# A change to a kernel

A Trainium2 kernel in raw Bass. Each change is traced through the code before it is run; then its result is given, and at the end why.

## The inputs

From the reference program:

~~~python
D_MODEL = 1024
BATCH = 1
SEQ = 256
DEPTH = 2
DEC_BATCH = 8
DEC_SEQ = 8
PAST_LEN = 256
PAGE_SIZE = 128
N_RET_LAYERS = DEPTH // 2
N_MOBA_LAYERS = DEPTH - N_RET_LAYERS
RET_HEADS = 4
RET_DK = D_MODEL // RET_HEADS
RET_DV = 2 * RET_DK
RET_VW = RET_HEADS * RET_DV
RET_CHUNK = 128
ROPE_BASE = 10000.0
MOBA_HEADS = 8
MOBA_HD = D_MODEL // MOBA_HEADS
MOBA_W = MOBA_HEADS * MOBA_HD
MOBA_BLOCK = 256
MOBA_TOPK = 3
MOBA_Q_BLOCK = 64
REL_BUCKETS = 32
REL_MAX_DIST = 128
EPS = 1e-6
kernel_name = "yoco_retention_moba_step"
_drawn_inputs = setup_inputs
def setup_inputs(seed: int = 0) -> dict:
    key = jax.random.key(seed)
    ks = jax.random.split(key, 20)
    n_pages = PAST_LEN // PAGE_SIZE
    n_used = DEC_BATCH * n_pages
    n_phys = n_used + n_used // 4
    def nrm(k, shape, scale):
        return jax.random.normal(k, shape, jnp.float32) * scale
    def gain(k, shape):
        return 1.0 + 0.02 * jax.random.normal(k, shape, jnp.float32)
    ret_in_w = 2 * RET_HEADS * RET_DK + 2 * RET_VW
    return {
        "x_prompt": nrm(ks[0], (BATCH, SEQ, D_MODEL), 1.0),
        "x_sample": nrm(ks[1], (DEC_BATCH, DEC_SEQ, D_MODEL), 1.0),
        "state_ret": nrm(ks[2], (N_RET_LAYERS, DEC_BATCH, RET_HEADS, RET_DK, RET_DV), RET_DK ** -0.5),
        "cache_k": nrm(ks[3], (n_phys, PAGE_SIZE, MOBA_HEADS, MOBA_HD), 1.0),
        "cache_v": nrm(ks[4], (n_phys, PAGE_SIZE, MOBA_HEADS, MOBA_HD), 1.0),
        "page_table": jax.random.permutation(ks[5], n_phys)[:n_used].reshape(DEC_BATCH, n_pages).astype(jnp.int32),
        "ret_norm_w": gain(ks[6], (N_RET_LAYERS, D_MODEL)),
        "ret_w_in": nrm(ks[7], (N_RET_LAYERS, D_MODEL, ret_in_w), D_MODEL ** -0.5),
        "ret_gn_w": gain(ks[8], (N_RET_LAYERS, RET_HEADS, RET_DV)),
        "ret_w_out": nrm(ks[9], (N_RET_LAYERS, RET_VW, D_MODEL), RET_VW ** -0.5),
        "kv_norm_w": gain(ks[10], (D_MODEL,)),
        "w_kv": nrm(ks[11], (D_MODEL, 2 * MOBA_W), D_MODEL ** -0.5),
        "k_norm_w": gain(ks[12], (MOBA_HD,)),
        "moba_norm_w": gain(ks[13], (N_MOBA_LAYERS, D_MODEL)),
        "moba_w_in": nrm(ks[14], (N_MOBA_LAYERS, D_MODEL, 2 * MOBA_W), D_MODEL ** -0.5),
        "q_norm_w": gain(ks[15], (N_MOBA_LAYERS, MOBA_HD)),
        "moba_w_out": nrm(ks[16], (N_MOBA_LAYERS, MOBA_W, D_MODEL), MOBA_W ** -0.5),
        "rel_bias": nrm(ks[17], (REL_BUCKETS, MOBA_HEADS), 0.5),
    }
def setup_inputs(seed=0):
    import zlib
    import numpy as np
    out = dict(_drawn_inputs(seed))
    spreads = {}
    factors = {'ret_gn_w': 5.472,
     'kv_norm_w': 2.907,
     'k_norm_w': 3.073,
     'moba_norm_w': 8.0,
     'q_norm_w': 8.0}
    for name, (base, spread) in spreads.items():
        noise = np.random.default_rng([zlib.crc32(name.encode()), seed]).standard_normal(out[name].shape)
        drawn = base * np.exp(spread * noise) if base else spread * noise
        out[name] = __import__('jax').numpy.asarray(drawn.astype(out[name].dtype))
    for name, factor in factors.items():
        out[name] = (out[name] * factor).astype(out[name].dtype)
    return out
~~~

## The kernel

This version passes the check below. Parts that the changes do not touch are left out, as marked.

~~~python
import math
from contextlib import ExitStack
import numpy as np
import concourse.bass as bass
from concourse import mybir
F32 = mybir.dt.float32
F32R = mybir.dt.float32r
I32 = mybir.dt.int32
ALU = mybir.AluOpType
ACT = mybir.ActivationFunctionType
AX = mybir.AxisListType
P = 128
D = 1024
KT = D // P
TP, TS = 256, 64
T = TP + TS
NSEQ, NEW = 8, 8
RH, DK, DV = 4, 256, 512
MH, HD = 8, 128
PAST, PAGE = 256, 128
NPG = PAST // PAGE
EPS = 1e-6
MASKED = -1e30
BUCKETS, MAX_DIST = 32, 128
# ... lines 25 to 31 stand in the diff
FIRST_K = (2, 3, 0, 1, 4, 5, 6, 7)
PAIRED = ("rv", "mk", "mv", "mo")
TILES = {"rq": 2, "rk": 2, "rv": 3, "rg": 2, "ro": 2, "mq": 2, "mk": 3, "mv": 3, "mg": 2, "mo": 3}
# ... lines 35 to 38 left out
C_KDP = C_QD + RH * TS
# ... lines 40 to 43 left out
def shape_constants():
# ... lines 45 to 49 left out
    scale = DK ** -0.5
# ... lines 51 to 60 left out
    for tile in range(2):
        tok = tile * P + np.arange(P)
        c[:, C_KDP + tile * RH:C_KDP + (tile + 1) * RH] = np.exp((TP - 1 - tok)[:, None] * lg[None, :]) * scale
    c[:TS, C_KDS:C_KDS + RH] = np.exp((NEW - 1 - t % NEW)[:, None] * lg[None, :]) * scale
# ... lines 65 to 72 left out
    bucket = np.where(dist < exact, dist, np.minimum(big, BUCKETS - 1))
    hot = (bucket[None, :] == np.arange(BUCKETS)[:, None])
# ... lines 75 to 82 stand in the diff
    return (3, 3, 3, 4, 3, 4)[n]
def tile_order(kind, a, b):
    return (2, 0, 1) if (kind, a, b) == ("mo", 1, 1) else tuple(range(TILES[kind]))
def make_schedule():
    chunks, steps, use, used = [], [], {}, [0] * 8
    def fill(bank, *key):
        use[(*key, bank)] = used[bank]
        used[bank] += 1
    tiles, tile_bank = [0], {}
    def chunk(kind, a, b, gaps):
        c = len(chunks)
        chunks.append((kind, a, b))
        steps.append(("CHUNK", c))
# ... lines 96 to 100 left out
        for i in tile_order(kind, a, b):
# ... lines 102 to 109 left out
            mid, end = gaps[i] if i < len(gaps) and isinstance(gaps[i], tuple) else ([], gaps[i] if i < len(gaps) else [])
            cut = size // 2 if mid else 0
            if mid:
                steps.append(("MM", c, i, at, 0, cut))
            if i in mids:
                steps.append(("WS", c + 1, mids[i]))
            for s in mid:
                add(*s)
            steps.append(("MM", c, i, at, cut, size))
            if whole == c:
                steps.append(("TILE", c, i, at))
            for s in end:
                add(*s)
        steps.append(("ENDCHUNK", c))
    banks = {"RP": (3,), "KT": (3, 4), "SC": (5,), "OP": (6, 7), "SF": (3, 4), "FX": (5,), "XC": (), "UP": (6, 7, 3, 4), "NA": (), "SS": (5,), "SR": (), "SG": (), "SM": (),
# ... lines 125 to 139 stand in the diff
            fill(xr_bank(s[1]), *s)
        if s == ("PV", 0):
            fill(7, "OSM")
        if s == ("NS",):
            fill(5, "NORM", 1)
        if s == ("QS", 0):
            fill(5, "QSS")
        steps.append(s)
# ... lines 148 to 165 left out
    for at, step in ((0, ("XC", 3, 0)), (0, ("XC", 3, 1)), (1, ("SH", 2)), (4, ("FX", 3)), (4, ("GNA", 3)), (5, ("SG", 3)),
                     (6, ("SS", 3)), (8, ("SR", 3)), (9, ("SM", 3)), (11, ("SH", 3)), (13, ("UP", 3, 0)), (16, ("UP", 3, 1)),
                     (19, ("UP", 3, 2)), (22, ("UP", 3, 3)), (24, ("US", 3))):
# ... lines 169 to 171 left out
    g[31].append(("NA", 0))
    g[29].append(("MB",))
# ... lines 174 to 179 left out
    mid = [[], [("RMS",), ("MP", 0), ("ME", 0)]] + [[("ME", n)] + ([("QS", 0)] if n == 5 else []) for n in range(1, MH - 1)]
    end = [[("NS",)]] + [[] for _ in range(MH - 1)]
    for kt in range(KT + 1):
        end[1 + (kt + 1) // 2].append(("NB", kt))
# ... lines 184 to 189 stand in the diff
    g = [[] for _ in range(30)]
# ... lines 191 to 204 stand in the diff
    g[29] += [("SD", 0), ("SD", 1)]
    g = halves(g)
    for c in range(4):
        chunk("mk", c // 2, c % 2, g[3 * c:3 * c + 3])
    chunk("mv", 0, 0, g[12:15])
    g = [[] for _ in range(34)]
    for n, at in enumerate((6, 6, 9, 9, 12, 12, 15, 15, 21, 21, 24, 24, 27, 27, 30, 30)):
        g[at].append(("PV", n))
    g[0].append(("SB", 0))
    g[1] += [("SB", 1), ("SA", 2)]
    g[2] += [("SA", 3), ("SD", 2)]
    g[3].append(("SD", 3))
# ... lines 217 to 219 left out
        for lag, kind in ((4, "A"), (7, "B"), (9, "C")):
# ... lines 221 to 224 left out
    for n, at in enumerate((27, 28, 30, 30, 31, 31)):
# ... lines 226 to 236 left out
def build(nc, a):
    chunks, steps, use = make_schedule()
    nchunks = len(chunks)
    ctx = ExitStack()
    with ctx:
        def sb(name, shape, dt=F32, stack=ctx):
            return stack.enter_context(nc.sbuf_tensor(name, shape, dt))
        def sem(name):
            return ctx.enter_context(nc.semaphore(name))
# ... lines 246 to 269 left out
        W_RET, W_KV, W_MOBA, W_GN, W_Q = 0, 8, 16, 24, 40
# ... lines 271 to 326 left out
        cache = mb("cache", [P, NCP, D])
        mkT = mb("mkT", [P, MH, T])
# ... lines 329 to 331 left out
        rows = mb("rows", [P, 3, 512])
        ktc = mb("ktc", [P, 2, MH, P])
        tb = mb("tb", [P, MH, TP])
        bs = mb("bs", [P, 2, PAST + NEW])
# ... lines 336 to 338 left out
        wide = mb("wide", [P, 16, P])
        slots = wide.ap().rearrange("p n (b x) -> p n b x", x=32)
        flat_ktc = ktc.ap().rearrange("p s h k -> p s (h k)")
        pp = flat_ktc[:, 0, 0:2 * (TP + P)].rearrange("p (s k) -> p s k", s=2)
        pt = flat_ktc[:, 1, 0:2 * (TP + P)].rearrange("p (s k) -> p s k", s=2)
        yf = flat_ktc[:, :, 2 * (TP + P):D]
# ... lines 345 to 350 stand in the diff
        q_rows = mvp[:, 1, 0:TP + P]
        ops = ps.ap().rearrange("p s t -> p (s t)")[:, 0:4 * P]
        yfs = wide.ap().rearrange("p n k -> p (n k)")[:, 0:4 * P].rearrange("p (h i) -> p h i", h=MH)
        key_sq = scr.ap().rearrange("p k t -> p (k t)")[:, 0:512]
        th = rows.ap().rearrange("p t e -> p (t e)").rearrange("p (s x) -> p s x", s=2)[:, :, 0:T]
        small = mb("small", [P, 48])
        knw = mb("knw", [P, HD])
# ... lines 358 to 360 left out
        kss = small[:, 36:44].rearrange("p (a b) -> p a b", a=2)
        moba.close()
        bank = [ctx.enter_context(nc.psum_tensor(f"bank{i}", [P, 512], F32)) for i in range(8)]
# ... lines 364 to 374 left out
        bank_read = [sem(f"bank_read{i}") for i in range(8)]
# ... lines 376 to 398 left out
        act_steps, dve_steps, pool_steps = sem("act_steps"), sem("dve_steps"), sem("pool_steps")
        table_loaded, knw_loaded, pages_loaded = sem("table_loaded"), sem("knw_loaded"), sem("pages_loaded")
        line_stored, lines_stored = sem("line_stored"), sem("lines_stored")
        bias_loaded, tb_loaded, bn_done = sem("bias_loaded"), sem("tb_loaded"), sem("bn_done")
        wide_cleared, pads_cleared = sem("wide_cleared"), sem("pads_cleared")
# ... lines 404 to 410 stand in the diff
        rows_stored, pair_half = sem("rows_stored"), sem("pair_half")
        sa_max, sa_exp, sa_done = sem("sa_max"), sem("sa_exp"), sem("sa_done")
# ... lines 413 to 418 left out
        class Steps:
            def __init__(self, eng, s):
                self.eng, self.s, self.n = eng, s, 0
            def __call__(self, ins):
                ins.then_inc(self.s, 1)
                self.n += 1
            def wait(self):
                self.eng.wait_ge(self.s, self.n)
        def await_free(pe, b, *key):
            if use[(*key, b)]:
                pe.wait_ge(bank_read[b], use[(*key, b)])
        def await_full(eng, b, *key):
            eng.wait_ge(bank_full[b], use[(*key, b)] + 1)
        def await_read(eng, b, *key):
            eng.wait_ge(bank_read[b], use[(*key, b)] + 1)
        def await_lo(eng, c, n):
            if c == 0 and n == 3:
# ... lines 436 to 455 stand in the diff
        lo_parts = [s for s in steps if s[0] in ("YB", "PG")]
# ... lines 457 to 460 left out
        def await_ret_over(eng):
            for s in range(RH * NSEQ - NST, RH * NSEQ):
                eng.wait_ge(st_stored[s % NST], 16 * (s // NST + 1))
            eng.wait_ge(fin_stored, 16 * RH)
            eng.wait_ge(y_lo_done, RH)
# ... lines 466 to 470 left out
        def y_parts(h):
            k0 = 4 * (h % 2)
            hi, lo = (ym_hi, ym_lo) if h < 2 else (xn_hi, xn_lo)
            return hi[:, k0:k0 + 4, 0:T], lo[:, k0:k0 + 4, :]
        def residual(n):
            return cache[0:TOK[n // 2][1], n // 2, 512 * (n % 2):512 * (n % 2) + 512]
        def up_bank(b, d):
            return (6, 7, 3, 4)[2 * (b % 2) + d]
        def tile_use(kind, i):
            c = [k for k, x in enumerate(chunks) if x[0] == kind and (kind not in PAIRED or x[2])][i // TILES[kind]]
            return next((s[3], *s[:3]) for s in steps if s[:3] == ("TILE", c, i % TILES[kind]))
        def await_chunk_used(eng, c):
            if chunks[c][0] in PAIRED and chunks[c][2] == 0:
                eng.wait_ge(pair_half, sum(x[0] in PAIRED and x[2] == 0 for x in chunks[0:c + 1]))
            else:
                await_full(eng, *next((s[3], *s[:3]) for s in steps if s[:3] == ("TILE", c, TILES[chunks[c][0]] - 1)))
        def chunk_source(c):
            kind, h, i = chunks[c]
            if kind in PAIRED:
                src, off = {"rv": (a["ret_w_in"][0], 2 * RH * DK), "mk": (a["w_kv"], 0), "mv": (a["w_kv"], D),
# ... lines 491 to 498 left out
            src, off = {"mq": (a["moba_w_in"][0], 0), "mg": (a["moba_w_in"][0], D)}[kind]
# ... lines 500 to 513 left out
        def _(sp):
# ... lines 515 to 519 left out
            def load_chunk(c):
# ... lines 521 to 525 left out
                to, src = chunk_view(w_raw, c, c % RAW), chunk_source(c)
                sp.dma_start(to, src).then_inc(w_loaded[c % RAW], 16)
# ... lines 528 to 545 left out
            def store_pair(pair):
                store_state(2 * pair)
# ... lines 548 to 566 stand in the diff
            sp.dma_start(st[:, 1, 0:D // 2], x_rows[1][:, 0:D // 2]).then_inc(x_loaded[1], 16)
            sp.dma_start(st[0:TS, 2, 0:D // 2], x_rows[2][:, 0:D // 2]).then_inc(x_loaded[2], 16)
            sp.dma_start(to[:, 2:4], src[:, 2:4]).then_inc(first_w_loaded, 16)
            sp.dma_start(st[:, 1, D // 2:D], x_rows[1][:, D // 2:D]).then_inc(x_rest[0], 16)
            sp.dma_start(st[0:TS, 2, D // 2:D], x_rows[2][:, D // 2:D]).then_inc(x_rest[1], 16)
            sp.dma_start(to[:, 0:2], src[:, 0:2]).then_inc(second_w_loaded, 16)
            sp.dma_start(to[:, 4:8], src[:, 4:8]).then_inc(w_loaded[0], 16)
# ... lines 574 to 580 left out
            for step in steps:
# ... lines 582 to 644 left out
                        sp.dma_start(a["ret_state_prompt"][0, 0, step[1]].rearrange("(k p) e -> p k e", p=P),
                                     fin[:, :, :]).then_inc(fin_stored, 16)
# ... lines 647 to 659 stand in the diff
                            r0 = 64 * (h % 2) + 32 * s + 16 * (h // 2 % 2)
                            sp.dma_start(bs[r0:r0 + 16, h // 4, :],
                                         bass.AP(scratch.tensor, h * LINE + FAR - PAST, [[0, 2], [skew, NEW], [1, PAST + NEW]]))\
# ... lines 663 to 670 stand in the diff
                            .then_inc(tb_loaded, 16)
# ... lines 672 to 678 stand in the diff
                elif kind == "PV" and 1 <= step[1] <= 16 - NCP:
                    load_page(15 + NCP + step[1])
                elif kind == "YA" and step[1] == 0:
                    for t in range(3):
                        await_read(sp, *tile_use("mv", 3 + t))
                    for t, (c0, m) in enumerate(TOK):
                        store(v_out[t], mvp[:, t, :] if t < 2 else mvs[0:TS, :])
                elif kind == "TILE" and chunks[step[1]][0] == "mo":
                    p, t = chunks[step[1]][1], step[2]
                    await_read(sp, *tile_use("mo", 3 * p + t))
                    sp.dma_start(y_out[t][:, 512 * p:512 * p + 512], rows[0:TOK[t][1], t, :]).then_inc(rows_stored, 16)
# ... lines 690 to 692 left out
            sp.wait_ge(rows_stored, 4 * 48)
            sp.wait_ge(stored, n_stored[0])
        @block.tensor
        def _(pe):
# ... lines 697 to 705 left out
            def project(step):
# ... lines 707 to 727 left out
                for pos in range(k0, k1):
# ... lines 729 to 753 left out
                    for n, (w, x) in enumerate(terms):
# ... lines 755 to 759 left out
                        if paired:
                            c0, m = TOK[i]
# ... lines 762 to 774 left out
            for step in steps:
# ... lines 776 to 876 left out
                elif kind == "UP":
# ... lines 878 to 883 left out
                    for q in range(4):
                        rows_at = slice(32 * q, 32 * q + 32)
# ... lines 886 to 892 left out
                elif kind == "SS":
                    pe.wait_ge(sq_sum_done, step[1] + 1)
                    await_free(pe, 5, *step)
                    close(pe.matmul(bank[5][:, 0:T], ones[:, :], scr[:, 4, :], start=True, stop=True), 5)
                elif kind == "BT":
                    pe.wait_ge(table_loaded, 32)
                    await_free(pe, 6, *step)
                    close(pe.matmul(bank[6][0:MH, 0:FAR + 1], relb[:, :], hot[:, :], start=True, stop=True), 6)
                elif kind == "QS":
                    g = step[1]
                    pe.wait_ge(q_sq_done, 4 * g + 4)
                    if g == 0:
                        pe.wait_ge(wide_cleared, 1)
                        await_free(pe, 5, "QSS")
# ... lines 907 to 914 left out
                elif kind == "QT":
                    await_read(pe, 5, "QSS")
                    await_free(pe, 7, *step)
                    for t in range(3):
# ... lines 919 to 930 stand in the diff
                            at = 32 * (2 * s + q % 2) - NEW * (q % 2)
# ... lines 932 to 950 stand in the diff
                        return pe.transpose(bank[6 + i][:, c0:c0 + P], rows[:, t, at:at + P], ident)
                    if c == 0:
                        pe.wait_ge(pads_cleared, 1)
                    for i in range(2):
                        await_free(pe, 6 + i, *step)
# ... lines 956 to 959 left out
                elif kind == "SN":
                    await_free(pe, 4, *step)
                    await_read(pe, 6, "KX", 3)
                    await_read(pe, 7, "KX", 3)
# ... lines 964 to 972 left out
                elif kind == "SB":
# ... lines 974 to 976 left out
                    await_free(pe, b, *step)
                    for pg in range(2):
                        pe.transpose(bank[b][:, P * pg:P * pg + P], scores_at(pair)[:, P * pg:P * pg + P], ident)
                    close(pe.transpose(bank[b][0:TS, PAST:PAST + P], scores_at(pair)[:, PAST:T], ident), b)
                elif kind == "PV":
                    m = step[1]
                    b, pg = m // 2, m % 2
                    if m == 0:
# ... lines 985 to 997 stand in the diff
                    pe.wait_ge(pads_cleared, 1)
                    await_read(pe, sb_bank(3), "SB", 3)
                    await_read(pe, *tile_use("mv", 5))
# ... lines 1001 to 1006 left out
                elif kind == "YT":
                    await_free(pe, 5, *step)
# ... lines 1009 to 1012 left out
                elif kind == "XR":
                    n = step[1]
                    b, (c0, m) = xr_bank(n), TOK[n // 2]
                    await_free(pe, b, *step)
# ... lines 1017 to 1019 left out
                elif kind == "A":
                    h = step[1]
                    if h == 0:
                        await_read(pe, 6, "KX", 3)
                        await_read(pe, 7, "KX", 3)
# ... lines 1025 to 1042 left out
        def _(act):
# ... lines 1044 to 1064 left out
            nk = 0
            for step in steps:
# ... lines 1067 to 1131 left out
                elif kind == "NORM":
                    def scaled(kt):
# ... lines 1134 to 1137 left out
                        src = xT[:, kt, :] if kt < 2 else bank[kt][:, 0:T]
                        act.activation(xn_hi[:, kt, 0:T], src, ACT.Copy,
                                       scale=wcols[:, W_RET + kt:W_RET + kt + 1]).then_inc(x_hi_done, 1)
# ... lines 1141 to 1166 left out
                elif kind == "TILE":
                    c, i, b = step[1:]
                    what, h, part = chunks[c]
                    if what in ("rq", "ro") and i == 1 and (what == "ro" or h) and part == 0 and (what == "rq" or h == 0):
                        last = h - 1 if what == "rq" else RH - 1
# ... lines 1172 to 1209 left out
                    elif what == "mk":
                        m = TOK[i][1]
                        src = bank[b]
                        if i == 2:
                            src = rows[:, i, :]
# ... lines 1215 to 1231 left out
                elif kind == "KT":
# ... lines 1233 to 1236 left out
                    for t in range(2):
                        ins = act.activation(kd[:, t, :], bank[3][:, DK * t:DK * t + DK], ACT.Copy,
                                             scale=cst[:, C_KDP + RH * t + h:C_KDP + RH * t + h + 1])
# ... lines 1240 to 1274 left out
                elif kind == "SF":
# ... lines 1276 to 1278 left out
                    for d in range(2):
                        await_full(act, 3 + d, *step)
                        act.activation(fin[:, d, :], bank[3 + d][:, :], ACT.Copy).then_inc(bank_read[3 + d], 1)
# ... lines 1282 to 1290 left out
                elif kind == "SH":
                    h = step[1]
                    act.wait_ge(y_done, h + 1)
                    if h == 2:
                        await_full(act, *tile_use("rg", 15))
                    act.activation(y_parts(h)[0], y_now(h), ACT.Copy).then_inc(y_hi_done, 1)
                elif kind == "MB":
                    await_ret_over(act)
                elif kind == "QR":
                    await_full(act, 5, "QSS")
                    act.activation(q_rows, bank[5][:, 0:TP + P], ACT.Copy).then_inc(bank_read[5], 1)
                elif kind == "QT":
# ... lines 1303 to 1305 left out
                        act.activation(roots[:, t], bank[7][:, P * t:P * t + P].rearrange("p (j m) -> p j m", m=32)[:, :, 0:2],
                                       ACT.Sqrt, bias=eps[:, 1:2])
# ... lines 1308 to 1314 stand in the diff
                    p = step[1]
                    act.wait_ge(sa_max, p + 1)
                    act.activation(scores_at(p), scores_at(p), ACT.Exp, bias=nmxs[:, p:p + 1],
                                   accum_out=dens[:, p:p + 1]).then_inc(sa_exp, 1)
                elif kind == "SB":
# ... lines 1320 to 1325 left out
                    if p == 2:
                        act.wait_ge(pv_done, 8)
                    act.activation(wide[:, 8 * (p % 2):8 * (p % 2) + 8, :].rearrange("p (x y) (s m k) -> p x (y s) m k", x=2, s=2, m=2)[:, :, :, :, 0:NEW],
                                   bank[b][:, 0:PAST].rearrange("p (y s x m t) -> p x (y s) m t", y=4, s=2, x=2, t=NEW), ACT.Copy)
                    act.activation(ptn[0:TS, p, :].rearrange("p (x y m) -> p x y m", x=2, y=4),
                                   bank[b][0:TS, PAST:PAST + P].rearrange("p (y x m) -> p x y m", x=2, y=4), ACT.Copy).then_inc(bank_read[b], 1)
                elif kind == "XR":
# ... lines 1333 to 1335 left out
                    act.wait_ge(pv_done, 13 + t)
                    act.activation(residual(n), bank[xr_bank(n)][0:m, :], ACT.Copy).then_inc(bank_read[xr_bank(n)], 1)
                elif kind == "YC":
                    await_full(act, 7, "OSM")
                    act.activation(ops, bank[7][:, :], ACT.Copy).then_inc(bank_read[7], 1)
                elif kind == "A":
                    h = step[1]
                    act.wait_ge(a_max, h + 1)
                    for n, cols in enumerate((slice(0, TP), slice(TP, TP + P))):
                        ins = act.activation(pp[:, h % 2, cols], pp[:, h % 2, cols], ACT.Exp, bias=nmx[:, h % 2, n:n + 1],
# ... lines 1346 to 1369 left out
        def _(dve):
# ... lines 1371 to 1401 left out
            nk = 0
            for step in steps:
# ... lines 1404 to 1406 left out
                elif kind == "NORM":
                    def scaled_lo(kt):
                        dve.wait_ge(x_hi_done, FIRST_K.index(kt) + 1)
                        src = xT[:, kt, :] if kt < 2 else bank[kt][:, 0:T]
# ... lines 1411 to 1433 left out
                elif kind == "ST" and step[1] == 0:
# ... lines 1435 to 1439 left out
                    for t, (c0, m) in enumerate(TOK):
                        ins = dve.tensor_scalar(diag[0:m, t, 0:m], ident[0:m, 0:m], rms[0:m, t:t + 1], None, ALU.mult)
# ... lines 1442 to 1475 left out
                elif kind == "TILE":
# ... lines 1477 to 1484 left out
                    elif what in ("rq", "rk"):
# ... lines 1486 to 1491 left out
                        dve.tensor_tensor(raw_qk[:, qk, i, :], bank[b][:, 0:T], rin[:, :], ALU.mult).then_inc(bank_read[b], 1)
                    elif what == "rg":
# ... lines 1494 to 1498 left out
                        dve.tensor_tensor(gs[:, 2 * part + i, :], bank[b][:, 0:T], rin[:, :], ALU.mult).then_inc(bank_read[b], 1)
# ... lines 1500 to 1506 left out
                    elif what == "mg":
                        await_full(dve, b, *step[:3])
                        dve.tensor_tensor(scr[:, 2 * h + i, :], bank[b][:, 0:T], rsb[:, :], ALU.mult).then_inc(bank_read[b], 1)
                    elif what == "mk":
# ... lines 1511 to 1535 stand in the diff
                        dve.wait_ge(half_done, n_half[0] + 1)
                        done(dve.tensor_tensor(rows[0:TS, i, :], rows[0:TS, i, :], residual(4 + h), ALU.add))
                        done.wait()
                        upper_half(rows[0:TS, i, :], b).then_inc(bank_read[b], 1)
                    elif what == "mo":
                        n = 2 * i + h
                        await_read(dve, xr_bank(n), "XR", n)
                        await_full(dve, b, *step[:3])
                        dve.wait_ge(rows_stored, 48 * (2 + h))
                        dve.tensor_tensor(rows[:, i, :], bank[b][:, :], residual(n), ALU.add).then_inc(bank_read[b], 1)
                elif kind == "SC":
# ... lines 1547 to 1554 left out
                    dve.tensor_tensor(sT[:, :], bank[5][:, 0:TP], dt[:, :], ALU.mult).then_inc(sT_done, 1)
# ... lines 1556 to 1558 left out
                    for g in range(2):
# ... lines 1560 to 1562 left out
                        ins = dve.tensor_tensor(s2_at[:, :, NEW * g:NEW * g + NEW], raw.rearrange("p (j t) -> p j t", j=4),
# ... lines 1564 to 1584 left out
                elif kind == "FX":
                    await_full(dve, 5, *step)
                    for g in range(2):
                        new = scr[:, 0:4, TP + TS // 2 * g:TP + TS // 2 * g + TS // 2].rearrange("p e (j t) -> p e j t", j=4)
                        out = bank[5][:, :].rearrange("p (e j x) -> p e j x", e=4, j=4)
                        ins = dve.tensor_copy(new, out[:, :, :, NEW * g:NEW * g + NEW])
# ... lines 1591 to 1612 left out
                elif kind == "SG":
# ... lines 1614 to 1616 left out
                    for e in range(4):
                        w = wcols[:, W_GN + 4 * h + e:W_GN + 4 * h + e + 1]
                        ins = dve.scalar_tensor_tensor(scr[:, e, :], scr[:, e, :], w, gs[:, e, :], ALU.mult, ALU.mult)
                    ins.then_inc(gated_done, 1)
                elif kind == "SM":
# ... lines 1622 to 1627 left out
                    if step[1] < RH - 1:
                        await_read(dve, *tile_use("rv", 3 * step[1] + 5))
# ... lines 1630 to 1638 left out
                elif kind == "BT":
                    await_full(dve, 6, *step)
                    done(dve.memset(line[:, :], MASKED))
                    done.wait()
                    dve.tensor_copy(line[:, 0:FAR + 1], bank[6][0:MH, 0:FAR + 1]).then_inc(bank_read[6], 1)
                elif kind == "QT":
                    await_read(dve, 7, *step)
                    done(dve.reciprocal(rsq[:, :], rsq[:, :]))
# ... lines 1647 to 1656 stand in the diff
                elif kind == "SE":
                    half = step[1]
                    dve.wait_ge(bias_loaded, 32 * MH)
                    for b in PS_BANKS:
                        await_full(dve, b, "PS", half)
                    for x in range(2):
                        for u in range(2):
                            b, p = PS_BANKS[2 * u + x], 2 * half + u
                            to = scores_at(p)[:, 0:PAST]
                            dve.scalar_tensor_tensor(to, bank[b][:, 0:PAST], rsq[:, 16 + p:17 + p], to if x else bs[:, u, 0:PAST],
                                                     ALU.mult, ALU.add).then_inc(bank_read[b], 1)
                        if x == 0:
                            await_read(dve, PS_BANKS[0], "PS", half)
                            await_read(dve, PS_BANKS[2], "PS", half)
                elif kind == "SA":
# ... lines 1672 to 1676 left out
                    ins = dve.scalar_tensor_tensor(scores_at(p)[:, PAST:T], bank[4][:, TS * p:TS * p + TS], r, bn[:, p, :],
                                                   ALU.mult, ALU.add)
                    if p == 3:
                        ins.then_inc(bank_read[4], 1)
# ... lines 1681 to 1728 left out
                elif kind == "PG":
# ... lines 1730 to 1732 left out
                    for n in range(2):
                        at = slice(32 * n, 32 * n + 32)
                        ins = dve.scalar_tensor_tensor(yfs[:, hs, at], bank[5][:, TP * n:TP * n + TP].rearrange("p (h m) -> p h m", h=MH)[:, hs, :],
# ... lines 1736 to 1741 left out
        def _(pool):
# ... lines 1743 to 1753 left out
            def spread_queries(h):
                g, x = h // 2, h // 2 % 2
                pool.wait_ge(q_done, h + 1)
                for e in range(4):
                    done.wait()
                    ins = pool.tensor_copy(slots[32 * g:32 * g + 32, 8 * (h % 2) + 2 * e:8 * (h % 2) + 2 * e + 2, :, 16 * x:16 * x + NEW],
# ... lines 1760 to 1767 left out
            for step in steps:
                kind = step[0]
                if kind == "TILE" and chunks[step[1]][0] in ("rq", "rk") and step[2] == 1:
# ... lines 1771 to 1790 left out
                    ins = pool.tensor_tensor(dst[:, 1, :], x1, x2, ALU.add)
                    ins.then_inc(rot_done, 1)
                    pool.wait_ge(rot_done, 2 * h + qk + 1)
                elif kind == "KT":
# ... lines 1795 to 1799 left out
                    for d in range(2):
                        ins = pool.tensor_tensor(qz_at(d), qT[:, d, TP:T].rearrange("p (g j t) -> p g j t", g=2, j=4), dec,
                                                 ALU.mult)
                    ins.then_inc(qz_done, 1)
# ... lines 1804 to 1810 left out
                elif kind == "MB":
                    await_ret_over(pool)
                    done(pool.memset(pick[:, :], 0.0))
                    done.wait()
                    pool.memset(pick[:, 1:2], 1.0)
                    pool.memset(wide[:, :, :], 0.0).then_inc(wide_cleared, 1)
                    pool.wait_ge(wide_cleared, 1)
                    pool.memset(mvs[TS:P, :], 0.0)
                    pool.memset(rows[TS:P, 2, :], 0.0)
                    pool.memset(ptn[TS:P, :, :], 0.0).then_inc(pads_cleared, 1)
                    pool.wait_ge(pads_cleared, 1)
# ... lines 1822 to 1829 stand in the diff
                            pool.wait_ge(wide_reset, 1)
                        pool.memset(slots[32 * g:32 * g + 32, :, :, 16:16 + NEW], 0.0).then_inc(wide_reset, 1)
                elif kind == "ME":
# ... lines 1833 to 1841 left out
                    done.wait()
                    for u in range(4):
                        at = TS // 2 * (u // 2)
                        ins = pool.tensor_tensor(bn[:, u, at:at + TS // 2].rearrange("p (b t) -> p b t", b=4),
# ... lines 1846 to 1848 left out
                    ins.then_inc(bn_done, 1)
# ... lines 1850 to 1868 left out
~~~

## The check

Each version is built for the chip and then run in the instruction-level simulator with its race detector on. The run must end, and the outputs must be finite and agree with the reference within bounds. A version can fail by a data race, a semaphore race, a deadlock, NaN or inf, wrong values, a read of memory that it has not written, or a refusal by the build. The simulator fills memory that was never written with NaN and refuses most reads of bytes that still belong to an earlier tile.

## Change 1, to the kernel above

~~~diff
--- before.py
+++ after.py
@@ -25,7 +25,7 @@
 CW = 2048
 RAW = 3
 NST = 8
-NCP = 4
+NCP, NSLOT = 4, 6
 FAR = PAST + NEW - 1
 LINE = 392
 TOK = [(0, P), (P, P), (TP, TS)]
@@ -75,8 +75,12 @@
     return c.astype(np.float32), eye.astype(np.float32), hot.astype(np.float32)
 PS_BANKS = (3, 4, 5, 6)
 def key_page(n):
-    q, s, pg = n // 4, n % 4 // 2, n % 2
+    q, pg, s = n // 4, n // 2 % 2, n % 2
     return NPG * (4 * (q // 2) + 2 * s + q % 2) + pg
+def page_slot(n):
+    return n if n < NSLOT else (n - 2) % NCP
+def page_count(n):
+    return sum(64 if m < 16 else 16 for m in range(n + 1) if page_slot(m) == page_slot(n))
 def sb_bank(pair):
     return (6, 3, 5, 5)[pair]
 def xr_bank(n):
@@ -125,15 +129,15 @@
              "GNA": (), "US": (), "SH": (), "BT": (6,), "NORM": (7,), "QS": (), "QSS": (7,), "QR": (), "KP": (), "KS": (),
              "KX": (6, 7), "SN": (4,), "MB": (), "SE": (), "SA": (), "SD": (), "SB": (), "PV": (), "YC": (), "YT": (5,), "PG": (), "YA": (), "YB": (),
              "A": (3,), "B": (4,), "C": (6,), "W": (), "SQ": (), "NS": (), "RMS": (), "MP": (), "ME": (), "NB": (),
-             "ST": (), "PN": (), "QT": (7,), "XR": ()}
+             "ST": (), "PN": (), "QT": (7,), "XR": (), "KN": ()}
     def add(*s):
         for b in banks[s[0]]:
             fill(b, *s)
         if s[0] == "XC" and s[2] == 0:
             fill(5, "UR", s[1])
-        if s[0] == "KS" and s[1] % 2 == 0:
+        if s[0] == "KS" and s[1] % 4 == 0:
             for b in PS_BANKS:
-                fill(b, "PS", s[1] // 2)
+                fill(b, "PS", s[1] // 4)
         if s[0] == "SB":
             fill(sb_bank(s[1]), *s)
         if s[0] == "XR":
@@ -184,6 +188,8 @@
     end[6].append(("ST", 1))
     for n in range(1, MH):
         end[n].append(("MP", n))
+    mid[6].append(("KP", 0))
+    mid[7].append(("KP", 1))
     g = [(mid[n], end[n]) for n in range(MH)]
     for c in range(4):
         chunk("mq", c, 0, g[2 * c:2 * c + 2])
@@ -191,14 +197,18 @@
     g[0].append(("ME", 7))
     g[3] += [("QS", 1), ("QR",)]
     g[5].append(("QT",))
-    for n, at in enumerate((0, 1, 2, 3, 6, 7, 8, 9, 12, 13, 14, 15, 18, 19, 20, 21)):
-        g[at].append(("KP", n))
-    for q, at in enumerate((5, 11, 17, 23)):
-        g[at].append(("KS", q))
-    g[12].append(("SE", 0))
-    g[24].append(("SE", 1))
-    g[14].append(("KX", 0))
-    g[16].append(("KX", 1))
+    g[0].append(("KP", 2))
+    g[1].append(("KP", 3))
+    for u, at in enumerate((4, 7, 10, 13, 16, 19, 22, 25)):
+        g[at].append(("KS", u))
+        if u < 6:
+            g[at + 1] += [("KP", 2 * u + 4), ("KP", 2 * u + 5)]
+    g[14].append(("SE", 0))
+    g[26].append(("SE", 1))
+    g[15].append(("KX", 0))
+    g[17].append(("KX", 1))
+    for n, at in enumerate((8, 10, 12, 20, 22, 24)):
+        g[at].append(("KN", n))
     g[26].append(("KX", 2))
     g[27].append(("KX", 3))
     g[28] += [("SN",), ("SA", 0), ("SA", 1)]
@@ -345,6 +355,7 @@
         flat_scr = scr.ap().rearrange("p k t -> p (k t)")
         ktc2 = flat_scr[:, DV:DV + 2 * D].rearrange("p (g x k) -> p g x k", g=2, k=P)
         late_ps = flat_scr[:, 6 * T:8 * T].rearrange("p (s t) -> p s t", s=2)
+        early_pages = mkT.ap().rearrange("p h t -> p (h t)")[:, 0:2 * D].rearrange("p (n x) -> p n x", n=2)
         own_q = mvp[:, :, D // 2:D].rearrange("p u (x) -> p u x")
         flat_sqs = mvp[:, 0, 0:4 * P]
         sqs = flat_sqs.rearrange("p (g u h s x m) -> p g u h s x m", g=2, u=2, h=2, s=2, x=2)
@@ -404,7 +415,8 @@
         wide_filled, wide_reset, kt_done, own_q_done = sem("wide_filled"), sem("wide_reset"), sem("kt_done"), sem("own_q_done")
         own_q_cleared = sem("own_q_cleared")
         q_sq_done = sem("q_sq_done")
-        cache_loaded = [sem(f"cache_loaded{i}") for i in range(NCP)]
+        cache_loaded = [sem(f"cache_loaded{i}") for i in range(NSLOT)]
+        rows_done = sem("rows_done")
         ks_done = sem("ks_done")
         pv_done = sem("pv_done")
         key_sq_done, key_sum_done, kss_done = sem("key_sq_done"), sem("key_sum_done"), sem("kss_done")
@@ -436,20 +448,22 @@
                 eng.wait_ge(first_lo_done, 1)
             else:
                 eng.wait_ge(w_lo_done, 4 * c + n if c else (2, 1, 3)[n])
-        def await_ks(eng, q):
-            if q % 2:
-                await_full(eng, PS_BANKS[-1], "PS", q // 2)
+        def await_ks(eng, u):
+            if u % 4 == 3:
+                await_full(eng, PS_BANKS[-1], "PS", u // 4)
             else:
-                eng.wait_ge(ks_done, q // 2 + 1)
+                eng.wait_ge(ks_done, u + 1 - (u + 1) // 4)
         def window(n, bb):
             return wide[:, n, 24 * bb:24 * bb + 32]
         def keys_turned(n):
-            at = ktc if n % 4 < 2 else ktc2
-            return at[:, n % 2, :, :]
+            return (ktc, ktc2)[n % 2][:, n // 2 % 2, :, :]
+        def page_at(n):
+            at = page_slot(n)
+            return cache[:, at, :] if at < NCP else early_pages[:, at - NCP, :]
         def scores_at(p):
             return ps[:, p, :] if p < 2 else late_ps[:, p - 2, :]
-        def page_loaded(n):
-            return 64 * (n // NCP + 1) if n < 16 else 64 * (16 // NCP) + 16 * ((n - 16) // NCP + 1)
+        def await_page(eng, n):
+            eng.wait_ge(cache_loaded[page_slot(n)], page_count(n))
         def x_pieces(c):
             return KT // 2 if chunks[c][0] in PAIRED else KT
         hi_parts = [s for s in steps if s[0] in ("YA", "PG")]
@@ -548,19 +562,20 @@
                 store_state(2 * pair + 1)
             def load_page(n):
                 m, vals = (n - 16, True) if n >= 16 else (key_page(n), False)
-                if n >= 16 + NCP:
-                    sp.wait_ge(pv_done, n - 15 - NCP)
-                elif n >= NCP:
-                    sp.wait_ge(kt_done, n - NCP + 1)
+                before = n - (NCP if n >= NCP + NSLOT else NSLOT)
+                if before >= 16:
+                    sp.wait_ge(pv_done, before - 15)
+                elif before >= 0:
+                    sp.wait_ge(kt_done, before + 1)
                 page = sp.value_load(pages[0:1, m:m + 1], min_val=0, max_val=a["cache_k"].shape[0] - 1)
                 if vals:
-                    sp.dma_start(cache[:, n % NCP, :], a["cache_v"][bass.ds(page, 1)].rearrange("o p h d -> p (o h d)"))\
-                        .then_inc(cache_loaded[n % NCP], 16)
+                    sp.dma_start(page_at(n), a["cache_v"][bass.ds(page, 1)].rearrange("o p h d -> p (o h d)"))\
+                        .then_inc(cache_loaded[page_slot(n)], 16)
                     return
                 src = a["cache_k"][bass.ds(page, 1)].rearrange("o (c i) h d -> i (o c) (h d)", i=32)
                 for g in range(4):
-                    sp.dma_start(cache[32 * g:32 * g + 32, n % NCP, :].rearrange("p (c x) -> p c x", c=4), src[:, :, 256 * g:256 * g + 256])\
-                        .then_inc(cache_loaded[n % NCP], 16)
+                    sp.dma_start(page_at(n)[32 * g:32 * g + 32, :].rearrange("p (c x) -> p c x", c=4), src[:, :, 256 * g:256 * g + 256])\
+                        .then_inc(cache_loaded[page_slot(n)], 16)
             to, src = chunk_view(w_raw, 0, 0), chunk_source(0)
             sp.dma_start(st[:, 0, :], x_rows[0]).then_inc(x_loaded[0], 16)
             sp.dma_start(ident, a["c_eye"][:, 0:P]).then_inc(eye_loaded, 16)
@@ -647,13 +662,14 @@
                 elif kind == "US":
                     store_pair(4 * step[1] + 3)
                     load_pair(4 * step[1] + 6)
-                elif kind == "ME" and 1 <= step[1] <= NCP:
+                elif kind == "ME" and 1 <= step[1] <= NSLOT and step[1] != 5:
                     if step[1] == 1:
                         sp.wait_ge(pages_loaded, 16)
                         await_ret_over(sp)
                         sp.dma_start(knw[:, :], bass.AP(a["k_norm_w"].tensor, 0, [[0, P], [1, HD]])).then_inc(knw_loaded, 16)
                     load_page(step[1] - 1)
                 elif kind == "ME" and step[1] == 5:
+                    load_page(4)
                     sp.wait_ge(lines_stored, 64)
                     for h in range(MH):
                         for s in range(2):
@@ -663,8 +679,8 @@
                                 .then_inc(bias_loaded, 16)
                 elif kind == "KP":
                     n = step[1]
-                    if n:
-                        load_page(n + 3)
+                    if 1 <= n <= 13:
+                        load_page(n + NSLOT - 1)
                     if n == 10:
                         await_full(sp, 5, "QSS")
                         sp.dma_start(tb[:, :, :], bass.AP(scratch.tensor, FAR - P, [[skew, P], [LINE, MH], [1, TP]]))\
@@ -672,7 +688,7 @@
                 elif kind == "KX" and step[1] % 2 == 0:
                     p = step[1] // 2
                     for t, (c0, m) in enumerate(TOK):
-                        await_read(sp, *tile_use("mk", 3 * p + t))
+                        sp.wait_ge(rows_done, 3 * p + t + 1)
                         sp.dma_start(k_out[t][:, 512 * p:512 * p + 512], rows[0:m, t, :]).then_inc(rows_stored, 16)
                 elif kind == "SN":
                     load_page(16 + NCP - 1)
@@ -919,12 +935,13 @@
                         mm = pe.transpose(bank[7][:, P * t:P * t + P], q_rows[:, P * t:P * t + P], ident)
                     close(mm, 7)
                 elif kind == "KS":
-                    q = step[1]
-                    pe.wait_ge(kt_done, 4 * q + 4)
+                    u = step[1]
+                    q, pg = u // 2, u % 2
+                    pe.wait_ge(kt_done, 2 * u + 2)
                     pe.wait_ge(wide_filled, MH)
-                    if q % 2 == 0:
+                    if u % 4 == 0:
                         for b in PS_BANKS:
-                            await_free(pe, b, "PS", q // 2)
+                            await_free(pe, b, "PS", u // 4)
                     last = {}
                     for e in range(4):
                         for s in range(2):
@@ -932,19 +949,19 @@
                             for h in range(2):
                                 for g in range(4):
                                     rows_at, c0 = slice(32 * g, 32 * g + 32), 32 * (2 * h + s)
-                                    keys_of = (ktc, ktc2)[s][rows_at, :, 4 * h + e, :]
-                                    last[g] = pe.matmul(bank[PS_BANKS[g]][c0:c0 + 32, 0:PAST], wide[rows_at, 8 * h + 2 * e + q // 2, at:at + 32],
-                                                        keys_of, start=q % 2 == 0 and e == 0, stop=q % 2 == 1 and e == 3,
+                                    keys_of = (ktc, ktc2)[s][rows_at, pg, 4 * h + e, :]
+                                    last[g] = pe.matmul(bank[PS_BANKS[g]][c0:c0 + 32, P * pg:P * pg + P],
+                                                        wide[rows_at, 8 * h + 2 * e + q // 2, at:at + 32], keys_of,
+                                                        start=u % 4 == 0 and e == 0, stop=u % 4 == 3 and e == 3,
                                                         skip_group_check=True)
-                    if q % 2:
+                    if u % 4 == 3:
                         for g in range(4):
                             close(last[g], PS_BANKS[g])
                     else:
                         last[3].then_inc(ks_done, 1)
                 elif kind == "KX":
                     c = step[1]
-                    for t in range(3):
-                        await_read(pe, *tile_use("mk", 3 * (c // 2) + t))
+                    pe.wait_ge(rows_done, 3 * (c // 2) + 3)
                     def key_columns(i, t):
                         c0 = TOK[t][0]
                         at = 256 * (c % 2) + P * i
@@ -985,13 +1002,13 @@
                         await_free(pe, 7, "OSM")
                     if m % 8 == 0:
                         await_read(pe, sb_bank(2 * (m // 8) + 1), "SB", 2 * (m // 8) + 1)
-                    pe.wait_ge(cache_loaded[(16 + m) % NCP], page_loaded(16 + m))
+                    await_page(pe, 16 + m)
                     for half_at in range(2):
                         u = 2 * (b // 4) + half_at
                         for j in range(4):
                             h = 4 * half_at + j
                             mm = pe.matmul(bank[7][32 * j:32 * j + 32, P * u:P * u + P], window(8 * half_at + 4 * (j // 2) + 2 * pg + j % 2, b % 4),
-                                           cache[:, (16 + m) % NCP, P * h:P * h + P], start=m == 0 and half_at == 0, stop=False,
+                                           page_at(16 + m)[:, P * h:P * h + P], start=m == 0 and half_at == 0, stop=False,
                                            skip_group_check=True)
                     mm.then_inc(pv_done, 1)
                 elif kind == "PN":
@@ -1308,7 +1325,16 @@
                     ins = act.activation(rsq[:, 16:20], bank[7][:, TP:TP + P].rearrange("p (j m) -> p j m", m=32)[:, :, 0],
                                          ACT.Sqrt, bias=eps[:, 1:2])
                     ins.then_inc(bank_read[7], 1)
+                elif kind == "KN":
+                    n = step[1]
+                    m = TOK[n % 3][1]
+                    await_read(act, *tile_use("mk", n))
+                    for d in range(4):
+                        ins = act.activation(rows[0:m, n % 3, P * d:P * d + P], rows[0:m, n % 3, P * d:P * d + P], ACT.Copy,
+                                             scale=kss[0:m, n % 2, d:d + 1])
+                    ins.then_inc(rows_done, 1)
                 elif kind == "KX":
+                    act.wait_ge(kt_done, NSLOT)
                     await_full(act, 7, *step)
                     act.activation(mkT[:, 2 * step[1] + 1, :], bank[7][:, 0:T], ACT.Copy).then_inc(bank_read[7], 1)
                 elif kind == "SA":
@@ -1511,25 +1537,27 @@
                         m = TOK[i][1]
                         if nk == 0:
                             dve.wait_ge(knw_loaded, 16)
-                        src = bank[b]
-                        if i == 2:
-                            src = rows[:, i, :]
+                        if i < 2:
+                            if h:
+                                dve.wait_ge(rows_stored, 48)
+                                await_full(dve, 7, "KX", 1)
+                            done(dve.tensor_tensor(rows[:, i, :].rearrange("p (h d) -> p h d", d=HD),
+                                                   bank[b][:, :].rearrange("p (h d) -> p h d", d=HD),
+                                                   knw[:, :].rearrange("p (o d) -> p o d", o=1).broadcast_to((P, 4, HD)), ALU.mult))
+                        else:
                             upper_half(rows[0:TS, i, :], b).then_inc(sum_done, 1)
                         dve.wait_ge(key_sq_done, nk + 1)
-                        if nk >= 2:
-                            await_read(dve, *tile_use("mk", nk - 2))
                         dve.tensor_reduce(kss[0:m, nk % 2, :], key_sq[0:m, :].rearrange("p (h d) -> p h d", d=HD), AX.X, ALU.add)\
                             .then_inc(key_sum_done, 1)
+                        done.wait()
+                        if i == 2:
+                            done(dve.tensor_tensor(rows[0:TS, i, :].rearrange("p (h d) -> p h d", d=HD),
+                                                   rows[0:TS, i, :].rearrange("p (h d) -> p h d", d=HD),
+                                                   knw[0:TS, :].rearrange("p (o d) -> p o d", o=1).broadcast_to((TS, 4, HD)), ALU.mult))
                         dve.wait_ge(kss_done, nk + 1)
-                        done(dve.reciprocal(kss[0:m, nk % 2, :], kss[0:m, nk % 2, :]))
-                        done.wait()
-                        if h:
-                            dve.wait_ge(rows_stored, 48)
-                            await_full(dve, 7, "KX", 1)
-                        for d in range(4):
-                            ins = dve.scalar_tensor_tensor(rows[0:m, i, P * d:P * d + P], src[0:m, P * d:P * d + P],
-                                                           kss[0:m, nk % 2, d:d + 1], knw[0:m, :], ALU.mult, ALU.mult)
-                        ins.then_inc(bank_read[b], 1)
+                        if i == 2:
+                            done.wait()
+                        dve.reciprocal(kss[0:m, nk % 2, :], kss[0:m, nk % 2, :]).then_inc(bank_read[b], 1)
                         nk += 1
                     elif what == "mo" and i == 2:
                         await_read(dve, xr_bank(4 + h), "XR", 4 + h)
@@ -1647,10 +1675,10 @@
                     done.wait()
                 elif kind == "KP":
                     n = step[1]
-                    dve.wait_ge(cache_loaded[n % NCP], page_loaded(n))
+                    await_page(dve, n)
                     if n >= 4:
-                        await_ks(dve, n // 4 - 1)
-                    dve.transpose(keys_turned(n), cache[:, n % NCP, :].rearrange("p (c x j) -> p x c j", c=4, j=32)).then_inc(kt_done, 1)
+                        await_ks(dve, n // 2 - 2)
+                    dve.transpose(keys_turned(n), page_at(n).rearrange("p (c x j) -> p x c j", c=4, j=32)).then_inc(kt_done, 1)
                 elif kind == "KX":
                     await_full(dve, 6, *step)
                     dve.tensor_copy(mkT[:, 2 * step[1], :], bank[6][:, 0:T]).then_inc(bank_read[6], 1)
@@ -1822,8 +1850,8 @@
                     done(pool.memset(bn[:, :, :], MASKED))
                 elif kind == "ME" and step[1] < MH - 1:
                     spread_queries(step[1])
-                elif kind == "KS" and step[1] == 3:
-                    await_ks(pool, 3)
+                elif kind == "KS" and step[1] == 7:
+                    await_ks(pool, 7)
                     pool.wait_ge(bn_done, 1)
                     for n, g in enumerate((1, 3)):
                         if n:
~~~

### Trace

**Step 1. The hunks in order.**
- `NSLOT = 6`. `key_page` swaps the roles of `s` and `pg`; `page_slot` and `page_count` are new.
- Schedule: `KS` now has 8 units, "PS" fills at `u % 4 == 0`, and a bankless step `KN` is added. `KP` 0 and 1 move into the mq chunks.
- `early_pages` views `mkT` columns 0:2048. `cache_loaded` has 6 semaphores, and `rows_done` is new.
- `await_ks`, `keys_turned`, `page_at`, `await_page` and `load_page` are rewritten.
- SP: `ME` loads pages 0 to 5, `KP` 1 to 13 load pages 6 to 18, and the `KX` stores wait on `rows_done`.
- PE: `KS` does one half of the keys per unit, `KX` waits on `rows_done`, and `PV` uses `page_at`.
- ACT: `KN` scales `rows` by `kss`; `KX` waits `kt_done` 6.
- DVE: the mk tile multiplies by `knw` first and takes the reciprocal last. `KP` uses the new helpers.
- Pool: `KS` 7 replaces `KS` 3.

**Step 2. Page slots.** Pages 0 to 5 take slots 0 to 5. Page 6 takes (6-2)%4 = 0, page 9 takes 3, page 10 takes 0, page 16 takes 2 and page 31 takes 1. In `load_page`, pages 6 to 9 have `before` 0 to 3, and page 10 has `before` 6, also in slot 0. Page 16 has `before` 12, in slot 2, so each refill follows its own slot's last user. `page_count(6)` is 64+64 = 128. `page_count(16)` counts pages 2, 8, 12 and 16 in slot 2: 3·64+16 = 208. Loads are 0 to 5 at `ME`, 6 to 18 at `KP`, 19 at `SN` and 20 to 31 at `PV`: each page once.

**Step 3. Keys and KS.** For n = 2u+s the transposed page goes to `(ktc, ktc2)[n % 2][:, n // 2 % 2]`, that is, half pg = u%2 of buffer s. `KS` reads `(ktc, ktc2)[s][rows_at, pg, ...]` after `kt_done` 2u+2, so pages and reads agree. `KP` 4 waits for unit 0 before overwriting pages 0 and 1's half; `KP` 14 waits for unit 5. `ks_done` rises for u = 0, 1, 2, 4, 5, 6, and `await_ks(5)` waits 6-6//4 = 5, which is correct. Units 3 and 7 use the bank close instead.

Accumulation: `start` holds at u%4 == 0 and e == 0, once per quadrant and bank. Unit 1 writes columns 128 to 255 with the bits clear, so it overwrites, as the Trainium skill's PSUM page states for a matmul without `first_mm`. Sound.

**Step 4. Does SP stall in a cycle?** At `KP` 5 (g[5]) SP loads page 10 and waits `kt_done` 7, so `KP` 6 at g[8]. That needs `KS` 1 at g[7] and page 6, requested at `KP` 1. At `KP` 11 (g[14]) it waits for 13, so `KP` 12 at g[17], while its own `KX` 0 stores stand at g[15]. DVE needs those stores (`rows_stored` 48) only at the first h = 1 tile, between g[18] and g[19], after `KP` 12. At `KP` 13 SP waits for `KP` 14 at g[20], with the `KX` 0 stores already issued. No cycle shows in these. Where SP issues chunk loads is left out.

**Step 5. The `mkT` alias.** Pages 4 and 5 land in `mkT` after `await_ret_over(sp)`, which ran at `ME` 1. Whatever else shares that space is left out. Before ACT writes `mkT` in `KX`, `act.wait_ge(kt_done, NSLOT)` requires `KP` 0 to 5 finished. DVE's own `KX` writes come after its `KP` reads with `await_ks` waits between. The later overwrite is guarded.

**Step 6. `kss` reuse.** The removed `await_read(... nk - 2)` protected `kss[:, nk % 2]`. Now ACT's `KN` nk-2 reads it. `KN` 0 is at g[8]; tile 2 falls between g[10] and g[11]. DVE's reduce waits `key_sq_done` nk+1. The increment site is in left-out ACT lines, but ACT's mk branch with its `src` choice appears to be where the squares are made, after `KN` 0 in ACT's queue. The Trainium skill's PSUM page calls ACT's queue strict FIFO, so the reduce would follow. No fault is taken from this.

**Step 7. The mk tile, i < 2, on DVE.** Before: `src = bank[b]` was read by DVE only after `dve.wait_ge(key_sq_done, nk + 1)` and `dve.wait_ge(kss_done, nk + 1)`. ACT's use of the finished bank therefore stood between the matmul and DVE's read. After, for nk = 0, h = 0, i = 0:
- `dve.wait_ge(knw_loaded, 16)`, a DMA issued back at `ME` 1;
- `if h:` is false;
- `done(dve.tensor_tensor(rows[:, i, :]..., bank[b][:, :]..., knw...))`;
- only then `dve.wait_ge(key_sq_done, nk + 1)`.

Question: what holds this read until PE has closed bank b? There is no `await_full` on bank b in the mk branch. The sibling branches `mg` and `mo` each carry `await_full(dve, b, *step[:3])` of their own, so a shared wait at the branch head would be redundant there; lines 1477 to 1484 are left out and cannot be inspected.

Do earlier DVE waits imply it? The tile step lies between g[6] and g[7]. DVE's latest printed wait on PE is `await_ks` in `KP` 4 and 5, for unit 0 at g[4]. PE's remaining matmuls of this tile come after that unit. So DVE can run ahead and read bank b while PE is still accumulating.

For nk = 1 and i = 1 there is again no wait on this tile's bank. For h = 1, `await_full(dve, 7, "KX", 1)` concerns bank 7 at g[17], before the tile's last matmuls after g[18]. For i = 2, `upper_half` keeps its previous place, its body unseen.

**Step 8. A second conflict at the same spot.** Even with a full-bank wait in an unseen line, ACT's mk branch has `src = bank[b]` for i < 2 and uses it for work that ends before `kss_done`. DVE's multiply now precedes the wait on `key_sq_done`, so ACT and DVE may read the same bank and quadrants together. The Trainium skill's PSUM page says a ScalarE read with a VectorE read on one bank and quadrant collides, reads against reads included. The old order kept them apart; the new one does not.

**Step 9. The rest.** The reciprocal releases `bank_read[b]` after `done.wait()` has seen the multiply and `key_sq_done` has passed, so `KN`'s `await_read` covers `rows` and `kss`. `KN`'s last copy raises `rows_done`; copies before it complete in order. PE's `KX` waits 3 or 6, with `KN` 2 at g[12] and `KN` 5 at g[24] both earlier in the schedule. Operands are legal: ACT in SBUF with a per-partition scale, DVE with one PSUM input.

**Step 10. Weighing.** The page ring, the split keys and the step order hold in the printed lines. The fault is the multiply moved ahead of its waits: it reads `bank[b]` unordered against PE's matmuls, and also against ACT's use of the bank. The order is missing on every schedule, so the race detector should report it at the first mk tile, before any output is compared. Stale or NaN data would be a consequence. The forecast is a data race on a PSUM bank; the doubt is a wait in left-out lines.

Verdict before the run: it fails with a data race (chance of passing: 9 in 100).

### Result

The version failed with a data race.

~~~text
PsumBankConflict: PSUM bank conflict (core 0): DVE READ(bank2) and the earlier PE WRITE(bank2) both use PSUM bank 2, partitions 0-31, and nothing orders them: the earlier instruction is PE instruction #2076 and engine DVE is only synchronized with PE instructions through #2064.
Prior Instruction I-3868 :  PE Matmult out=[dt.float32@bank2_set:[[512, 128], [1, 512]]] in=[dt.float32r@w_lo_set+3584:[[4096, 128], [1, 512]], dt.float32r@xn_hi_set+2688:[[3072, 128], [1, 128]]] start_tensor_calc=False stop_tensor_calc=True tile_size=(128, 128) tile_position=(0, 0)  update:S[bank_full2]++1
Current Instruction I-7179 : DVE TensorTensor wait:S[knw_loaded]>=16 out=[dt.float32@rows_set:[[1536, 128], [1, 512]]] in=[dt.float32@bank2_set:[[512, 128], [1, 512]], dt.float32@knw_set:[[128, 128], [0, 4], [1, 128]]] op=AluOpType.mult  update:S[dve_steps]++1
~~~

## Trying a fix

Step 7 found this fault: DVE's multiply by `knw` reads bank 2 unordered against PE #2076, DVE being synchronized only through #2064. Step 8's ACT read needs the same cure, so `key_sq_done` must be waited for before the multiply. That wait orders DVE behind ACT's squaring and, likely through ACT's own wait, behind PE.

A second fault from the same change is missed by step 4. `("PS", 1)` now fills bank 6 at `KS` 4 in `g[16]`, while `KX` 1 stands in `g[17]`. Its `await_free` needs the read in `SE` 1, at `g[26]`, which needs `KS` 7, queued on PE behind `KX` 1: a cycle. `KX` 1 must precede `KS` 4. `g[15]`, after `KX` 0, is the nearest place by appending.

~~~diff
--- before.py
+++ after.py
@@ -207,5 +207,5 @@
     g[26].append(("SE", 1))
     g[15].append(("KX", 0))
-    g[17].append(("KX", 1))
+    g[15].append(("KX", 1))
     for n, at in enumerate((8, 10, 12, 20, 22, 24)):
         g[at].append(("KN", n))
@@ -1542,4 +1542,5 @@
                                 dve.wait_ge(rows_stored, 48)
                                 await_full(dve, 7, "KX", 1)
+                            dve.wait_ge(key_sq_done, nk + 1)
                             done(dve.tensor_tensor(rows[:, i, :].rearrange("p (h d) -> p h d", d=HD),
                                                    bank[b][:, :].rearrange("p (h d) -> p h d", d=HD),
~~~

The multiply now follows ACT's squaring, so neither PE's writes nor ACT's read should meet it in the bank. ACT's squares do not need the multiply, so the wait adds no printed cycle. `KX` 1 finds bank 6 released by DVE's `KX` 0 copy, and `KS` 4 then waits for `KX` 1. `rows_done` 3 comes from `KN` 2 at `g[12]`. The remaining risk is left-out code around the earlier `KP` 0 and 1 and the space under `mkT`. Chance of passing: 72 in 100.

The patched version failed with a data race.

~~~text
RaceCondition: Single-core race (core 0)
WRITE(cache) without proper synchronization with prior op WRITE(cache) that updates cache_loaded0 to 320, but this WRITE only waited on cache_loaded0 >= 304. The prior op is SDMA packets on HWDGE queue of SP (qSPDynamicHW) engines 0,1,2,3,4,5,6,7,8,9,10,11,12,13,14,15 (#308 on engine 0).
Prior Instruction I-1225 :  SP DMACopy out=[dt.float32@cache_set:[[4096, 128], [1, 1024]], R64[SP_bcreg0_lo:SP_bcreg0_hi]] in=[dt.float32@in_cache_v_set:R[SP_tmp_1223][[1024, 128], [1, 1024]], R64[SP_bcreg0_lo:SP_bcreg0_hi]] queue=qSPDynamicHW mode=Copy oob_is_err=True cce_op=AluOpType.bypass single_packet=False ant_dge_precooked=True  update:S[cache_loaded0]+=16
[cut]
~~~

### A second try, on top of the first

The first fault is gone; another now shows. Slot 0 takes keys 0, 6, 10 and 14, 4·64 = 256, then values 18, 22, 26 and 30. So 320 is page 30's load, and the unsynchronized write had reached only 304, page 26, that is `pv_done` 11 or more. The message is cut before naming that write; ACT's `XR` fits, likely with `t` as `n // 2`.

Its wait, `13 + t`, assumes page 28+t last in slot t. Change 1's `page_slot` puts pages 28 to 31 in slots 2, 3, 0 and 1. `XR` 0 thus overwrites slot 0 after `PV` 12, although `PV` 14 still needs it. A later wait for `XR` 0, on `PV` 14, would close a cycle: PE's `XR` 1 needs ACT's `XR` 0 read of bank 3 and stands ahead of `PV` 14. The repair gives t = 0, 1, 2 slots 2, 1, 0, with waits 13, 16, 15.

~~~diff
--- before.py
+++ after.py
@@ -488,5 +488,5 @@
             return hi[:, k0:k0 + 4, 0:T], lo[:, k0:k0 + 4, :]
         def residual(n):
-            return cache[0:TOK[n // 2][1], n // 2, 512 * (n % 2):512 * (n % 2) + 512]
+            return cache[0:TOK[n // 2][1], 2 - n // 2, 512 * (n % 2):512 * (n % 2) + 512]
         def up_bank(b, d):
             return (6, 7, 3, 4)[2 * (b % 2) + d]
@@ -1360,5 +1360,5 @@
                     t, m = n // 2, TOK[n // 2][1]
                     await_full(act, xr_bank(n), *step)
-                    act.wait_ge(pv_done, 13 + t)
+                    act.wait_ge(pv_done, 13 + -(n // 2) % NCP)
                     act.activation(residual(n), bank[xr_bank(n)][0:m, :], ACT.Copy).then_inc(bank_read[xr_bank(n)], 1)
                 elif kind == "YC":
~~~

Slot 2 is last read by `PV` 12, slot 1 by `PV` 15 and slot 0 by `PV` 14, so the waits cover each last reader. `XR` 0 and 1 keep their count of 13. `XR` 2 to 5 likely stand after `PV` 15 in the schedule, so the higher counts should close no cycle. The printed `mo` readers follow through `residual`, and slot 3 stays untouched as before. A left-out line that names a residual slot directly is the main risk. Chance of passing: 85 in 100.

The patched version passed the check.

The passing run bears out the new slots and waits; the reading of the unnamed write as `XR`, a guess, fits it. The patched version was not run on a chip. The patch cures the fault: each `XR` waits for its slot's last reader. The first try gives up the multiply's overlap with ACT's squaring. Its `KX` 1 move was never tested alone. By the same count, slot 3 with `13 + t` would suit `XR` 2 and 3, since page 29 is read by `PV` 13; a left-out line may use slot 3.

## Why change 1 failed

The deciding rule, from the message and the Trainium skill's PSUM page: two engines may use one PSUM bank and quadrant only if something orders them. In the kernel before, `src = bank[b]` was read only after the waits on `key_sq_done` and `kss_done`. The wait on `knw_loaded` counts a DMA and says nothing of this tile's matmuls on PE.

The second run's rule: whatever reuses a ring's slot must be ordered after that slot's last load and last reader, so a new slot map must be carried to every later user. Before the change page 28 + t stood in slot t, and `13 + t` counted its reader.

A chip would be harmed by the bank fault. The PSUM page gives `PSUM_COLLISION` and mostly wrong data for a TensorE write against a VectorE read, and an early read could also take a partial sum. Not run on a chip.

The trace in hindsight. The forecast was right. Step 7 decided it, finding no wait on the tile's bank before the multiply at nk = 0.

Step 10 is false where it says that the page ring and the step order hold in the printed lines. Step 4 looked only at SP's waits, so the cycle on PE through `KX` 1 and `("PS", 1)` went unseen. No run reported it: the first stopped at the bank conflict, and `KX` 1 had been moved before the second. Step 2 followed the ring only through its loads and did not check `residual`; the second run reported that fault for slot 0. With `13 + t`, `XR` 2 and 3 on slot 1 waited for `pv_done` 14, while page 31 needs 16, but ACT also waits for their transposes, which PE issues after `PV` 15, so slot 1 was ordered.

The result settles step 7's open doubt over the unprinted branch head: no `await_full` there covers this read. Step 8's ACT read beside DVE's was not reported; it rests on left-out ACT lines and stays likely. In the patched version the multiply follows the `key_sq_done` wait, so that version does not have it if, as step 6 supposes, the squares are what raises the semaphore. Step 6 found no `kss` fault; the patched version passed with no wait added at that reduce, which agrees.

To carry over. When a PSUM read is moved up within an engine's branch, list the waits that it now precedes and check that those still standing before it imply the bank's closing matmul and any other engine's earlier access to that bank and quadrant; a wait on a DMA for the other operand does not by itself. When a ring's slots are renumbered, recount the waits of everything that later reuses them.
